# A change to a kernel

A Trainium2 kernel in raw Bass. Each change is traced through the code before it is run; then its result is given, and at the end why.

## The inputs

From the reference program:

~~~python
D_MODEL = 1024
BATCH = 1
SEQ = 512
DEPTH = 1
NORM_EPS = 1e-6
NEG_INF = -1e30
TOP_BONUS = 1e9
NUM_BUCKETS = 32
T5_MAX_DISTANCE = 128
NSA_HEADS = 8
NSA_KV_GROUPS = 2
NSA_HEAD_DIM = 64
CMP_LEN = 32
CMP_STRIDE = 16
SEL_BLOCK = 64
SEL_TOPK = 16
WINDOW = 512
NSA_Q_BLOCK = 128
NSA_WIDTH = NSA_HEADS * NSA_HEAD_DIM
NSA_KV_WIDTH = NSA_KV_GROUPS * NSA_HEAD_DIM
N_NSA_BRANCH = 3
GLA_HEADS = 4
GLA_KEY_DIM = 64
GLA_VAL_DIM = 128
GLA_GATE_RANK = 16
GLA_GATE_TAU = 16.0
GLA_CHUNK = 64
MOBA_HEADS = 8
MOBA_HEAD_DIM = 64
MOBA_BLOCK = 256
MOBA_TOPK = 3
MOBA_Q_BLOCK = 32
MOBA_WIDTH = MOBA_HEADS * MOBA_HEAD_DIM
N_BRANCHES = 3
FFN_HIDDEN = ((8 * D_MODEL + 3 * 256 - 1) // (3 * 256)) * 256
D_IN = sum(SPLIT_SIZES)
kernel_name = 'hybrid_nsa_gla_moba_block'
_drawn_inputs = setup_inputs
def setup_inputs(seed: int = 0) -> dict:
    key = jax.random.key(seed)
    ks = jax.random.split(key, 22)
    L, dk = DEPTH, NSA_HEAD_DIM
    def nrm(k, shape, scale):
        return jax.random.normal(k, shape, jnp.float32) * scale
    return {
        'x': nrm(ks[0], (BATCH, SEQ, D_MODEL), 1.0),
        'rel_bias': nrm(ks[1], (NUM_BUCKETS, NSA_HEADS + MOBA_HEADS), 0.2),
        'norm_mix_pre': 1.0 + nrm(ks[2], (L, D_MODEL), 0.02),
        'norm_mix_post': 1.0 + nrm(ks[3], (L, D_MODEL), 0.02),
        'norm_ffn_pre': 1.0 + nrm(ks[4], (L, D_MODEL), 0.02),
        'norm_ffn_post': 1.0 + nrm(ks[5], (L, D_MODEL), 0.02),
        'w_in': nrm(ks[6], (L, D_MODEL, D_IN), D_MODEL ** -0.5),
        'nsa_pe_k': nrm(ks[7], (L, CMP_LEN, dk), 0.1),
        'nsa_pe_v': nrm(ks[8], (L, CMP_LEN, dk), 0.1),
        'nsa_cmp_k_w1': nrm(ks[9], (L, CMP_LEN * dk, dk), (CMP_LEN * dk) ** -0.5),
        'nsa_cmp_k_w2': nrm(ks[10], (L, dk, dk), dk ** -0.5),
        'nsa_cmp_v_w1': nrm(ks[11], (L, CMP_LEN * dk, dk), (CMP_LEN * dk) ** -0.5),
        'nsa_cmp_v_w2': nrm(ks[12], (L, dk, dk), dk ** -0.5),
        'gla_gate_w2': nrm(ks[13], (L, GLA_GATE_RANK, GLA_HEADS * GLA_KEY_DIM), GLA_GATE_RANK ** -0.5),
        'gla_gate_b': nrm(ks[14], (L, GLA_HEADS * GLA_KEY_DIM), 0.1),
        'gla_norm': 1.0 + nrm(ks[15], (L, GLA_VAL_DIM), 0.02),
        'w_branch_a': nrm(ks[16], (L, NSA_WIDTH, D_MODEL), NSA_WIDTH ** -0.5),
        'w_branch_b': nrm(ks[17], (L, GLA_HEADS * GLA_VAL_DIM, D_MODEL), (GLA_HEADS * GLA_VAL_DIM) ** -0.5),
        'w_branch_c': nrm(ks[18], (L, MOBA_WIDTH, D_MODEL), MOBA_WIDTH ** -0.5),
        'w_out': nrm(ks[19], (L, D_MODEL, D_MODEL), D_MODEL ** -0.5),
        'w_ffn_in': nrm(ks[20], (L, D_MODEL, 2 * FFN_HIDDEN), D_MODEL ** -0.5),
        'w_ffn_out': nrm(ks[21], (L, FFN_HIDDEN, D_MODEL), FFN_HIDDEN ** -0.5),
    }
def setup_inputs(seed=0):
    import zlib
    import numpy as np
    out = dict(_drawn_inputs(seed))
    spreads = {}
    factors = {'norm_mix_post': 3.635,
     'norm_ffn_pre': 3.462,
     'norm_ffn_post': 16.234,
     'nsa_pe_k': 34.768,
     'gla_norm': 3.809,
     'rel_bias': 2.716,
     'nsa_pe_v': 4.48}
    for name, (base, spread) in spreads.items():
        noise = np.random.default_rng([zlib.crc32(name.encode()), seed]).standard_normal(out[name].shape)
        drawn = base * np.exp(spread * noise) if base else spread * noise
        out[name] = jnp.asarray(drawn.astype(out[name].dtype))
    for name, factor in factors.items():
        out[name] = (out[name] * factor).astype(out[name].dtype)
    return out
~~~

## The kernel

This version passes the check below. Parts that the changes do not touch are left out, as marked.

~~~python
from contextlib import ExitStack
import numpy as np
import concourse.bass as bass
from concourse import mybir
F32 = mybir.dt.float32
F32R = mybir.dt.float32r
BF16 = mybir.dt.bfloat16
U16 = mybir.dt.uint16
U8 = mybir.dt.uint8
ALU = mybir.AluOpType
ACT = mybir.ActivationFunctionType
AX = mybir.AxisListType
P = 128
SEQ, D = 512, 1024
NT = SEQ // P
KD = D // P
# ... lines 17 to 20 left out
CHUNK = 1024
RAW_SLOTS, SPLIT_SLOTS = 4, 2
# ... lines 23 to 29 stand in the diff
            + [("cq", j) for j in range(4)] + [("ck", j) for j in range(4)] + [("cv", j) for j in range(4)])
C_MERGE = len(STRAIGHT)
C_OUT = C_MERGE + 8 * 6
# ... lines 33 to 42 stand in the diff
SBUF_BASE = 16512
LEVELS = [64, 32, 16, 8, 4, 2, 1]
def single_bank_chunks():
    index, n = {}, 0
    for c, (kind, j) in enumerate(STRAIGHT):
        if kind in ("bv", "br", "nv", "cv"):
            continue
        if kind in ("w1k", "w1v") and j == 1:
            index[c] = n - 1
            continue
        index[c] = n
        n += 1
# ... lines 55 to 61 stand in the diff
NSA_UNITS = [(br, 4 * g + p, i) for p in range(4) for g in range(2) for i in TILE_ORDER for br in ("s", "w")]
# ... lines 63 to 69 stand in the diff
    with ctx:
        def sem(name):
            return ctx.enter_context(nc.semaphore(name))
        bank = [ctx.enter_context(nc.psum_tensor(f"bank{i}", [P, 512], F32)) for i in range(8)]
        def at(kib, name, shape, dt=F32):
            return nc.alloc_sbuf_tensor_at(name, shape, dt, offset=int(SBUF_BASE + kib * 1024))
        hh = at(0, "h_hi", [P, KD, SEQ], F32R)
        hl = at(16, "h_lo", [P, KD, SEQ], F32R)
        raw = at(32, "w_raw", [P, RAW_SLOTS, CHUNK])
        wh = at(48, "w_hi", [P, SPLIT_SLOTS, CHUNK], F32R)
        wl = at(56, "w_lo", [P, SPLIT_SLOTS, CHUNK], F32R)
        small = at(64, "small", [P, S_END])
        ident = at(67, "ident", [P, P])
        tri = at(67.5, "tri", [P, P])
        lmask = at(106, "lmask", [P, 8, P], U16)
        gate = at(69, "gate", [P, NT, 24])
        stat = at(69.5, "stat", [P, 96])
        minus_half = at(69.875, "minus_half", [P, 4])
        gsq = at(70, "gsq", [P, 512])
# ... lines 89 to 91 left out
        fullb = at(104, "fullb", [P, 2, 512])
        ghid = at(104, "ghid", [64, 6, P])
# ... lines 94 to 100 stand in the diff
        aqh = at(112, "aq_hi", [P, 4, SEQ], F32R)
# ... lines 102 to 110 left out
        gr = at(172, "gr", [P, NT, 512])
        gz = at(180, "gz", [P, 1024])
        zz = at(184, "zz", [P, 2, 1024])
# ... lines 114 to 120 stand in the diff
        sc = at(164, "sc", [P, 8, 512])
# ... lines 122 to 142 left out
        wpost = at(104, "wpost", [P, D])
        wfpre = at(108, "wfpre", [P, D])
# ... lines 145 to 147 left out
        wfpost = at(160, "wfpost", [P, D])
        act = at(72, "act", [P, NF, SEQ])
# ... lines 150 to 156 stand in the diff
        w_hi = sem("w_hi")
        w_lo_pool, w_lo_dve = sem("w_lo_pool"), sem("w_lo_dve")
        w_used = sem("w_used")
        const_ready, zeros_ready = sem("const_ready"), sem("zeros_ready")
# ... lines 161 to 166 stand in the diff
        tm_done, tm_exp = sem("tm_done"), sem("tm_exp")
        tm_free = [sem(f"tm_free{t}") for t in range(NT)]
# ... lines 169 to 175 stand in the diff
        ot_full = sem("ot_full")
        hid_u, hid_e, hid_ready, cmp_ready = sem("hid_u"), sem("hid_e"), sem("hid_ready"), sem("cmp_ready")
        cs_full, cs_sub, cs_exp, cs_prob, cs_tr, cs_T = (sem("cs_full"), sem("cs_sub"), sem("cs_exp"),
                                                         sem("cs_prob"), sem("cs_tr"), sem("cs_T"))
        bias_ready, s_full, s_max, s_exp = sem("bias_ready"), sem("s_full"), sem("s_max"), sem("s_exp")
# ... lines 181 to 199 left out
        def single_out(eng, c):
            eng.wait_ge(s_free[SINGLE[c] % 2], SINGLE[c] // 2 + 1)
# ... lines 202 to 206 left out
        def y_tile_done(eng, t):
            if t < NT - 1:
                eng.wait_ge(y_full, t + 1)
            else:
                eng.wait_ge(w_used, C_OUT + 8)
        def aux_full(eng, name):
            eng.wait_ge(aux_done, AUX_AT[name] + 1)
        def aux_out(eng, name):
# ... lines 215 to 220 stand in the diff
            return STRAIGHT.index((kind, j))
# ... lines 222 to 280 left out
        def compressed_scores(ve, link):
            for t in range(NT):
                ve.wait_ge(cs_full, t // 2 + 1)
                ins = ve.tensor_tensor(pcs[:, 8 * t:8 * t + 8, :], bank[6 + t // 2][:, 256 * (t % 2):256 * (t % 2) + 256]
# ... lines 285 to 300 left out
        def attention_dve(ve, link):
# ... lines 302 to 306 left out
            for u in range(STEPS):
                if u < len(UNITS):
                    n = P * (UNITS[u][2] + 1)
                    k, first, _ = head_of(u)
# ... lines 311 to 315 left out
                    ve.tensor_tensor_reduce(sc[:, u % 8, 0:n], score_bank(u)[:, 0:n], fullb[:, k % 2, 512 - n:512],
                                            -1.0, 3e38, ALU.add, ALU.min, ast[:, u % 8, 0:1]).then_inc(s_max, 1)
                    if first and k + 1 < 16:
# ... lines 319 to 325 stand in the diff
                    if br == "m":
# ... lines 327 to 415 left out
        def _(sp):
# ... lines 417 to 423 stand in the diff
                    lo_split(sp, c - RAW_SLOTS)
                sp.dma_start(raw[:, c % RAW_SLOTS, :], wpack[c, :, :]).then_inc(w_in[c % RAW_SLOTS], 16)
            first = C_MERGE + 2 * RAW_SLOTS
            for c in range(first):
# ... lines 428 to 435 stand in the diff
                    sp.wait_ge(w_lo_dve, i * RAW_SLOTS + (c - RAW_SLOTS + 1 - C_MERGE))
                    sp.dma_start(raw[:, c % RAW_SLOTS, :],
                                 wpack[bass.ds(i * RAW_SLOTS + c, 1), :, :].rearrange("o p n -> (o p) n")
# ... lines 439 to 445 stand in the diff
            sp.wait_ge(stored, 16 * NT)
        @block.gpsimd
        def _(pool):
            pool.memset(ident[:, :], 0.0).then_inc(zeros_ready, 1)
# ... lines 450 to 496 left out
        def _(sa):
            sa.dma_start(onehot[:, :].bitcast(U16), onehot_d[:, :]).then_inc(onehot_in, 16)
            sa.dma_start(lmask[:, :, :], mask_d[:, :, :]).then_inc(mask_in, 16)
            def hi(c):
                s, b = c % RAW_SLOTS, c % SPLIT_SLOTS
                n = WIDTH.get(STRAIGHT[c][0], CHUNK) if c < C_MERGE else CHUNK
                landed(sa, s, c // RAW_SLOTS)
# ... lines 504 to 509 stand in the diff
                ps = bank[i % 8]
                if i < 2:
                    for k in range(2):
                        ins = sa.activation(cmpb[:, 2 * i + k].rearrange("p h n -> p n h"),
                                            ps[:, 256 * k:256 * k + 256].rearrange("p (n h) -> p n h", h=8),
                                            ACT.Copy)
                else:
# ... lines 517 to 533 stand in the diff
            for c in range(C_MERGE):
                kind, j = STRAIGHT[c]
                hi(c + 2)
                ps = single_bank(c) if c in SINGLE else None
# ... lines 538 to 546 stand in the diff
                    sa.activation(gk[:, 512 * j:512 * j + 512], ps[:, :], ACT.Copy).then_inc(done, 1)
                elif kind in ("kc", "vc"):
                    kv = 0 if kind == "kc" else 1
                    sa.activation(kxh[:, kv, 0:16, 0:31],
                                  ps[:, 0:496].rearrange("p (n l) -> p l n", l=16), ACT.Copy).then_inc(s_hi, 1)
# ... lines 552 to 557 left out
                elif kind in ("aq", "cq"):
                    sa.activation((aqh if kind == "aq" else cqh)[:, j, :], ps[:, :], ACT.Copy,
                                  scale=0.125).then_inc(s_hi, 1)
# ... lines 561 to 570 left out
                elif kind == "nv" and j == 1:
                    for t in range(NT):
                        tile_done(sa, c, 2, t)
                        sa.activation(av[:, t, :], bank[t][:, 0:256], ACT.Copy).then_inc(tm_free[t], 1)
                elif kind == "cv" and j == 3:
# ... lines 576 to 582 stand in the diff
                    sa.wait_ge(softplus, 1)
# ... lines 584 to 615 stand in the diff
                                      ACT.Copy, scale=small[:, S_GNORM:S_GNORM + 1]).then_inc(ot_hi, 1)
                    sa.wait_ge(hid_u, 1)
                    sa.activation(ghid[:, 3, :], ghid[:, 2, :], ACT.Exp, scale=-1.0).then_inc(hid_e, 1)
# ... lines 619 to 699 left out
        def _(ve):
            chain = [0]
            def link(ins):
                chain[0] += 1
                ins.then_inc(dchain, 1)
                ve.wait_ge(dchain, chain[0])
# ... lines 706 to 715 left out
            for t in range(2):
                ve.wait_ge(x_in[t], 16)
                link(ve.tensor_tensor_reduce(gv[:, 2 * t:2 * t + 2, :].rearrange("p a b -> p (a b)"), xs[:, t, :],
                                             xs[:, t, :], 1.0, 0.0, ALU.mult, ALU.add, stat[:, 12 + t:13 + t]))
# ... lines 720 to 733 stand in the diff
                ve.tensor_tensor(wl[:, b, :], raw[:, c % RAW_SLOTS, :], wh[:, b, :].bitcast(F32),
                                 ALU.subtract).then_inc(w_lo_dve, 1)
            def gla_sub(l):
                s = LEVELS[l]
                z, b = level_view(zz[:, l % 2, :], s), level_view(bT[:, :], s)
                n = 512 // s
                if l == 0:
                    ve.wait_ge(ls_ready, 1)
                    aux_out(ve, "bT1")
                    aux_out(ve, "bT0")
                if l >= 2:
                    aux_full(ve, f"lv{l - 2}_3")
                ref = b[:, :, 0, s - 1:s].broadcast_to([P, n, s])
                ve.tensor_tensor(z[:, :, 0, :], ref, b[:, :, 0, :], ALU.subtract).then_inc(e_ready, 1)
                ve.tensor_tensor(z[:, :, 1, :], b[:, :, 1, :], ref, ALU.subtract).then_inc(e_ready, 1)
            def gla_mul(l):
                s = LEVELS[l]
                z = level_view(zz[:, l % 2, :], s)
                ve.wait_ge(ex_ready, l + 1)
                if l == 0:
                    single_out(ve, slot_of("bq", 1))
                    single_out(ve, slot_of("bk", 0))
                    single_out(ve, slot_of("bk", 1))
                ve.tensor_tensor(z[:, :, 0, :], z[:, :, 0, :], level_view(gk[:, :], s)[:, :, 0, :],
                                 ALU.mult).then_inc(z_ready, 1)
                ve.tensor_tensor(z[:, :, 1, :], z[:, :, 1, :], level_view(gq[:, :], s)[:, :, 1, :],
                                 ALU.mult).then_inc(z_ready, 1)
            def gla_pick(l):
                for t in range(NT):
                    aux_full(ve, f"lv{l}_{t}")
                    if l == 0 and t == 0:
                        ve.wait_ge(mask_in, 16)
                        ve.wait_ge(const_ready, 3)
                    if l > 0:
                        aux_out(ve, f"lv{l - 1}_{t}")
                    ve.copy_predicated(attnT[:, t, :, :], lmask[:, l:l + 1, :].broadcast_to([P, 4, P]),
                                       aux_bank(f"lv{l}_{t}")[:, :].rearrange("p (h c) -> p h c", h=4)
                                       ).then_inc(aux_free[AUX_AT[f"lv{l}_{t}"] % 2], 1)
            def silu_r(t):
                ve.wait_ge(tm_exp, t + 1)
                link(ve.tensor_scalar(gr[:, t, :], gr[:, t, :], 1.0, None, ALU.add))
                link(ve.reciprocal(gr[:, t, :], gr[:, t, :]))
                ve.tensor_tensor(gr[:, t, :], gr[:, t, :], bank[t][:, :], ALU.mult).then_inc(tm_free[t], 1)
            for c in range(C_MERGE):
# ... lines 778 to 791 stand in the diff
                    ve.wait_ge(pe_col, kv + 1)
# ... lines 793 to 808 left out
                elif kind in ("ks", "kw", "aq", "cq", "ck"):
# ... lines 810 to 814 left out
                    ve.scalar_tensor_tensor(out=l_[:, k, :], in0=ps[:, :],
                                            scalar=0.125 if kind in ("aq", "cq") else 1.0,
# ... lines 817 to 825 stand in the diff
                                         aux_bank(f"z{k}")[:, :].rearrange("p (t n) -> p t n", t=2),
                                         small[:, S_GB:S_GB + 256].unsqueeze(1).broadcast_to([P, 2, 256]),
                                         ALU.add).then_inc(aux_free[AUX_AT[f"z{k}"] % 2], 1)
                    ve.wait_ge(softplus, 3)
                    aux_out(ve, "z0")
# ... lines 831 to 844 stand in the diff
                    gla_pick(7)
# ... lines 846 to 855 stand in the diff
                        if t == 0:
                            ve.tensor_copy(state[:, :, :], ps_s).then_inc(aux_free[AUX_AT["s0"] % 2], 1)
# ... lines 858 to 874 left out
                    for h in range(4):
                        ins = ve.scalar_tensor_tensor(out=gr[:, t, P * h:P * h + P], in0=ps_o[:, P * h:P * h + P],
# ... lines 877 to 883 stand in the diff
                                                in0=bank[t][:, :].rearrange("p (h c) -> p h c", h=4),
                                                scalar=small[:, S_GNORM:S_GNORM + 1],
                                                in1=obh[:, :, P * t:P * t + P].bitcast(F32), op0=ALU.mult,
                                                op1=ALU.subtract).then_inc(tm_free[t], 1)
# ... lines 888 to 893 left out
                    ve.wait_ge(hid_e, 1)
# ... lines 895 to 901 stand in the diff
                        link(ve.tensor_copy(ckh[64 * g:64 * g + 64, :], ps_c[0:64, 32 * g:32 * g + 32]))
# ... lines 903 to 1022 left out
        def _(te):
# ... lines 1024 to 1029 left out
            def three(out, lh, ll, rh, rl, start, stop):
                mm(out, ll, rh, start=start, stop=False, skip_group_check=True)
                mm(out, lh, rl, start=False, stop=False, skip_group_check=True)
                return mm(out, lh, rh, start=False, stop=stop, skip_group_check=True)
            def feature_major(out, b, k0=0, nk=KD, xh=hh, xl=hl):
                for k in range(nk):
                    last = three(out, wh[:, b, k * P:k * P + P], wl[:, b, k * P:k * P + P], xh[:, k, :], xl[:, k, :],
                                 k == 0, k == nk - 1)
                return last
# ... lines 1039 to 1041 left out
            for i in range(10):
# ... lines 1043 to 1049 left out
                else:
                    for k in range(32):
                        d = P - (32 * (i - 2) + k) + D0
                        last = mm(bank[i % 8][:, 16 * k:16 * k + 16], onehot[:, d:d + P], rel3[:, :],
# ... lines 1054 to 1064 stand in the diff
                if n >= 2:
                    te.wait_ge(aux_free[n % 2], n // 2)
                else:
                    te.wait_ge(h_lo, 8)
            def level(l):
                for t in range(NT):
                    name = f"lv{l}_{t}"
                    aux_free_for(name)
                    if l < 7:
                        te.wait_ge(z_ready, 2 * l + 2)
                    for h in (0, 2, 1, 3):
                        b, p = 64 * (h % 2), h // 2
                        if h == 1:
                            other_rows(last)
                        cols = slice(512 * p + P * t, 512 * p + P * t + P)
                        kk = zz[b:b + 64, l % 2, cols] if l < 7 else gk[b:b + 64, cols]
                        qq = zz[b:b + 64, l % 2, cols] if l < 7 else gq[b:b + 64, cols]
                        last = mm(aux_bank(name)[:, P * h:P * h + P], kk, qq, start=True, stop=True)
                    last.then_inc(aux_done, 1)
            def token_major(c):
# ... lines 1085 to 1087 left out
                for t in range(NT):
# ... lines 1089 to 1091 left out
                    for k in range(nk):
                        cols = slice(k * width, k * width + width)
# ... lines 1094 to 1099 left out
            def chunk(c):
                kind, j = STRAIGHT[c]
# ... lines 1102 to 1119 stand in the diff
                    kv = 0 if kind == "w1k" else 1
                    ps = single_bank(c)
# ... lines 1122 to 1133 left out
                else:
                    last = feature_major(single_bank(c)[:, :], b)
# ... lines 1136 to 1150 stand in the diff
                            aux_free_for(name)
                        last = mm(aux_bank(name)[:, 256 * (t % 2):256 * (t % 2) + 256], gsq[0:16, t * P:t * P + P],
# ... lines 1153 to 1159 stand in the diff
                        for t in range(NT):
# ... lines 1161 to 1169 stand in the diff
                        for t in range(2 * k, 2 * k + 2):
                            for p in range(2):
# ... lines 1172 to 1179 stand in the diff
                    te.wait_ge(tm_free[t], 1)
# ... lines 1181 to 1197 left out
                    if t < 3:
                        aux_free_for(f"s{t}")
                        for p in range(2):
                            last = mm(aux_bank(f"s{t}")[:, 256 * p:256 * p + 256],
# ... lines 1202 to 1215 stand in the diff
                    mm(ps[0:64, 0:64], small[0:64, S_CK2:S_CK2 + 64], ghid[:, 5, 0:64], start=True, stop=True)
                    mm(ps[0:64, 64:128], ghid[:, 5, 64:128], small[0:64, S_CV2:S_CV2 + 64], start=True,
                       stop=True).then_inc(aux_done, 1)
# ... lines 1219 to 1224 left out
            with te.Fori(0, 4) as i:
                for s in range(6):
                    c = C_MERGE + 2 * s
# ... lines 1228 to 1234 stand in the diff
                    if s % 3 == 0:
# ... lines 1236 to 1242 stand in the diff
                half, q = m // 4, m % 4
# ... lines 1244 to 1247 left out
                for t in range(NT):
                    for k in range(2):
                        kk = 2 * q + k
                        cols = slice(512 * k, 512 * k + 512)
# ... lines 1252 to 1265 left out
            with te.Fori(0, NF // 2) as i:
                for f in range(2):
                    te.wait_ge(f_free, i * 2 + f + 1)
                    for part in range(2):
                        c = C_FIN + 2 * f + part
                        te.wait_ge(w_hi, i * 4 + c + 1)
# ... lines 1272 to 1282 stand in the diff
                lo_split(te, C_FOUT + k)
# ... lines 1284 to 1318 left out
def distance_onehot():
    d = np.arange(D_TABLE) - D0
    table = np.zeros((97, D_TABLE), np.uint16)
    for k in range(3):
        cols = np.nonzero(d >= 0)[0]
# ... lines 1324 to 1330 left out
def pack_weights(a):
    w, out = a["w_in"][0], []
    packed = np.zeros((N_CHUNKS, P, CHUNK), np.float32)
    def tiles(m):
# ... lines 1335 to 1343 stand in the diff
            out.append(tiles(np.concatenate([w[:, 64 * j:64 * j + 64], w[:, 64 * (j + 4):64 * (j + 4) + 64]], 1)))
        elif kind in ("bv", "br", "cv"):
# ... lines 1346 to 1372 left out
def pack_small(a):
# ... lines 1374 to 1379 left out
    for g in range(2):
        s[64 * g:64 * g + 64, S_PEK:S_PEK + 32] = a["nsa_pe_k"][0].T
# ... lines 1382 to 1394 stand in the diff
    nc = bacc.Bacc("TRN2", target_bir_lowering=False, num_devices=1)
    args = [nc.dram_tensor(n, v.shape, mybir.dt.from_np(v.dtype), kind="ExternalInput").ap()
            for n, v in arrays.items()]
    args.append(nc.dram_tensor("x_out", (1, SEQ, D), F32, kind="ExternalOutput").ap())
    program(nc, *args)
    return run_bass_kernel_spmd(nc, [arrays], core_ids=[0]).results[0]["x_out"]
~~~

## The check

Each version is built for the chip and then run in the instruction-level simulator with its race detector on. The run must end, and the outputs must be finite and agree with the reference within bounds. A version can fail by a data race, a semaphore race, a deadlock, NaN or inf, wrong values, a read of memory that it has not written, or a refusal by the build. The simulator fills memory that was never written with NaN and refuses most reads of bytes that still belong to an earlier tile.

## Change 1, to the kernel above

~~~diff
--- before.py
+++ after.py
@@ -23,7 +23,7 @@
 A_Q, A_KC, A_VC, A_KS, A_VS, A_KW, A_VW, A_G = 0, 512, 640, 768, 896, 1024, 1152, 1280
 B_Q, B_K, B_V, B_R, B_LR = 1304, 1560, 1816, 2328, 2840
 C_Q, C_K, C_V, M_G = 2856, 3368, 3880, 4392
-STRAIGHT = ([("ag", 0), ("blr", 0), ("bq", 0), ("bq", 1), ("bk", 0), ("bk", 1)]
+STRAIGHT = ([("agl", 0), ("bq", 0), ("bq", 1), ("bk", 0), ("bk", 1)]
             + [("bv", j) for j in range(4)] + [("br", j) for j in range(4)]
             + [("kc", 0), ("vc", 0), ("w1k", 0), ("w1k", 1), ("w1v", 0), ("w1v", 1), ("ks", 0), ("kw", 0)]
             + [("nv", 0), ("nv", 1)] + [("aq", j) for j in range(4)]
@@ -33,10 +33,10 @@
 C_FIN = C_OUT + 8
 C_FOUT = C_FIN + 2 * NF
 N_CHUNKS = C_FOUT + NF
-WIDTH = {"ag": KD * 24, "blr": KD * 16}
+WIDTH = {"agl": KD * 64}
 FIRST_MOBA = STRAIGHT.index(("cq", 0))
 CMP_BACK = FIRST_MOBA + 3
-S_GNORM, S_GB, S_W2, S_REL, S_PEK, S_PEV, S_CK2, S_CV2, S_END = 0, 1, 257, 513, 529, 561, 593, 657, 721
+S_GNORM, S_GB, S_W2, S_REL, S_PEK, S_PEV, S_CK2, S_CV2, S_PRE, S_END = 0, 1, 257, 513, 529, 561, 593, 657, 721, 729
 D0, D_TABLE = 544, 1056
 GELU_1 = 2 * (2 / np.pi) ** 0.5
 GELU_3 = GELU_1 * 0.044715
@@ -55,7 +55,7 @@
     return index
 SINGLE = single_bank_chunks()
 TM_USE = {"bv": 0, "br": 1, "ot": 2, "nv": 3, "cv": 4}
-AUX = (["lrT", "z0", "z1", "bT0", "bT1"] + [f"lv{l}_{t}" for l in range(8) for t in range(NT)]
+AUX = (["gates", "z0", "z1", "bT0", "bT1"] + [f"lv{l}_{t}" for l in range(8) for t in range(NT)]
        + ["kd0", "kd1", "o0", "s0", "o1", "s1", "o2", "s2", "o3", "cmp"])
 AUX_AT = {name: i for i, name in enumerate(AUX)}
 TILE_ORDER = (3, 0, 2, 1)
@@ -63,7 +63,7 @@
 MOBA_UNITS = [("m", h, i) for h in range(8) for i in TILE_ORDER]
 UNITS = NSA_UNITS + MOBA_UNITS
 N_NSA = len(NSA_UNITS)
-T_LAG, PV_LAG = 5, 7
+T_LAG, PV_LAG = 6, 8
 STEPS = len(UNITS) + PV_LAG + 2
 def program(nc, wpack, small_d, rows_d, onehot_d, mask_d, x_d, out_d):
     ctx = ExitStack()
@@ -94,7 +94,6 @@
         cmpb = at(108, "cmpb", [P, NT, 8, 32])
         xs = at(112, "xs", [P, NT, D])
         onehot = at(128, "onehot", [97, D_TABLE], BF16)
-        wpre = at(131, "wpre", [P, D])
         rel3 = at(136, "rel3", [97, 16], BF16)
         relb = at(136.25, "relb", [96, 3, 16], BF16)
         relr = at(136.5, "relr", [96, 2, 16])
@@ -114,7 +113,6 @@
         bT = at(192, "bT", [P, 1024])
         attnT = at(196, "attnT", [P, NT, 4, P])
         state = at(204, "state", [P, 2, 256])
-        lr = at(206, "lr", [P, NT, 16])
         ebl = at(206.5, "ebl", [P, 8])
         pcs = at(188, "pcs", [P, NT * 8, 32])
         pcT = at(192, "pcT", [P, NT, 256])
@@ -150,7 +148,7 @@
         ash = at(116, "as_hi", [P, 2, SEQ], F32R)
         asl = at(120, "as_lo", [P, 2, SEQ], F32R)
         silu = at(124, "silu", [P, 2, SEQ])
-        small_in, onehot_in, mask_in, wpre_in = sem("small_in"), sem("onehot_in"), sem("mask_in"), sem("wpre_in")
+        small_in, onehot_in, mask_in = sem("small_in"), sem("onehot_in"), sem("mask_in")
         x_in = [sem(f"x_in{t}") for t in range(NT)]
         xr_in, posts_in, wfpost_in, stored = sem("xr_in"), sem("posts_in"), sem("wfpost_in"), sem("stored")
         w_in = [sem(f"w_in{s}") for s in range(RAW_SLOTS)]
@@ -161,6 +159,7 @@
         dchain = sem("dchain")
         rel_ready, table_full, table_out = sem("rel_ready"), sem("table_full"), sem("table_out")
         sq_act, ms_ready, rstd_ready, xn_ready = sem("sq_act"), sem("ms_ready"), sem("rstd_ready"), sem("xn_ready")
+        xn_act = sem("xn_act")
         xT_full, h_hi, h_lo = sem("xT_full"), sem("h_hi"), sem("h_lo")
         s_free = [sem("s_free4"), sem("s_free5")]
         s_hi = sem("s_hi")
@@ -169,7 +168,7 @@
         aux_done = sem("aux_done")
         aux_free = [sem("aux_free6"), sem("aux_free7")]
         gate_ready, pe_col = sem("gate_ready"), sem("pe_col")
-        lr_ready, softplus, ls_ready = sem("lr_ready"), sem("softplus"), sem("ls_ready")
+        softplus, ls_ready = sem("softplus"), sem("ls_ready")
         e_ready, ex_ready, z_ready = sem("e_ready"), sem("ex_ready"), sem("z_ready")
         kd_ready, o_sq, o_ms, o_rstd = sem("kd_ready"), sem("o_sq"), sem("o_ms"), sem("o_rstd")
         state_ready, o_ready, ot_hi = sem("state_ready"), sem("o_ready"), sem("ot_hi")
@@ -215,6 +214,8 @@
             eng.wait_ge(aux_free[AUX_AT[name] % 2], AUX_AT[name] // 2 + 1)
         def aux_bank(name):
             return bank[6 + AUX_AT[name] % 2]
+        def input_bank(k):
+            return bank[(k + 4) % 8]
         def single_bank(c):
             return bank[4 + SINGLE[c] % 2]
         def slot_of(kind, j=0):
@@ -319,7 +320,7 @@
                         if k > 0:
                             ve.wait_ge(s_max, u)
                         full_bias(k + 1)
-                v = u - 1
+                v = u - 2
                 if 0 <= v < len(UNITS):
                     br, h, i = UNITS[v]
                     ve.wait_ge(s_exp, v + 1)
@@ -417,7 +418,6 @@
             sp.dma_start(small[:, :], small_d[:, :]).then_inc(small_in, 16)
             for t in range(NT):
                 sp.dma_start(xs[:, t, :], x_d[t * P:(t + 1) * P, :]).then_inc(x_in[t], 16)
-            sp.dma_start(wpre[:, :], rows_d[0, :, :]).then_inc(wpre_in, 16)
             def fetch(c):
                 if c >= RAW_SLOTS:
                     sp.wait_ge(w_hi, c - RAW_SLOTS + 1)
@@ -428,8 +428,8 @@
                 fetch(c)
             sp.wait_ge(s_max, len(UNITS))
             sp.dma_start(xr[:, :, :], x_d.rearrange("(t p) d -> p t d", p=P)).then_inc(xr_in, 16)
-            sp.dma_start(wpost[:, :], rows_d[1, :, :]).then_inc(posts_in, 16)
-            sp.dma_start(wfpre[:, :], rows_d[2, :, :]).then_inc(posts_in, 16)
+            sp.dma_start(wpost[:, :], rows_d[0, :, :]).then_inc(posts_in, 16)
+            sp.dma_start(wfpre[:, :], rows_d[1, :, :]).then_inc(posts_in, 16)
             with sp.Fori(0, (N_CHUNKS - first) // RAW_SLOTS) as i:
                 for j in range(RAW_SLOTS):
                     c = first + j
@@ -439,7 +439,7 @@
                                  ).then_inc(w_in[c % RAW_SLOTS], 16)
             for c in range(first + (N_CHUNKS - first) // RAW_SLOTS * RAW_SLOTS, N_CHUNKS):
                 fetch(c)
-            sp.dma_start(wfpost[:, :], rows_d[3, :, :]).then_inc(wfpost_in, 16)
+            sp.dma_start(wfpost[:, :], rows_d[2, :, :]).then_inc(wfpost_in, 16)
             for t in range(NT):
                 sp.wait_ge(out_ready, t + 1)
                 sp.dma_start(out_d[0, t * P:(t + 1) * P, :], x1[:, t, :]).then_inc(stored, 16)
@@ -504,6 +504,12 @@
                 if c >= SPLIT_SLOTS:
                     sa.wait_ge(w_used, c - SPLIT_SLOTS + 1)
                 sa.activation(wh[:, b, 0:n], raw[:, s, 0:n], ACT.Copy).then_inc(w_hi, 1)
+            for t in (2, 3):
+                sa.wait_ge(x_in[t], 16)
+                if t == 3:
+                    sa.wait_ge(sq_act, 1)
+                sa.activation(gr[:, 0:2, :].rearrange("p a b -> p (a b)"), xs[:, t, :], ACT.Square,
+                              accum_out=stat[:, 12 + t:13 + t]).then_inc(sq_act, 1)
             sa.wait_ge(small_in, 16)
             for i in range(10):
                 sa.wait_ge(table_full, i + 1)
@@ -517,17 +523,14 @@
                     ins = sa.activation(band[:, :, 32 * (i - 2):32 * (i - 1)].rearrange("p h c -> p c h"),
                                         ps[:, :].rearrange("p (c h) -> p c h", h=16), ACT.Copy)
                 ins.then_inc(table_out, 1)
-                if i in (4, 6):
-                    t = i // 2
-                    sa.wait_ge(x_in[t], 16)
-                    sa.activation(gr[:, 0:2, :].rearrange("p a b -> p (a b)"), xs[:, t, :], ACT.Square,
-                                  accum_out=stat[:, 12 + t:13 + t]).then_inc(sq_act, 1)
-                    sa.wait_ge(sq_act, t - 1)
+            sa.wait_ge(rstd_ready, 1)
+            sa.activation(xs[:, 1, :], xs[:, 1, :], ACT.Copy, scale=stat[:, 5:6]).then_inc(xn_act, 1)
             hi(0)
             hi(1)
             for k in range(KD):
                 sa.wait_ge(xT_full, k + 1)
-                sa.activation(hh[:, k, :], bank[k][:, :], ACT.Copy).then_inc(h_hi, 1)
+                sa.activation(hh[:, k, :], input_bank(k)[:, :], ACT.Copy,
+                              scale=small[:, S_PRE + k:S_PRE + k + 1]).then_inc(h_hi, 1)
             def prep_exp(l):
                 sa.wait_ge(e_ready, 2 * l + 2)
                 sa.activation(zz[:, l % 2, :], zz[:, l % 2, :], ACT.Exp).then_inc(ex_ready, 1)
@@ -538,9 +541,9 @@
                 done = s_free[SINGLE[c] % 2] if c in SINGLE else None
                 if c in SINGLE:
                     sa.wait_ge(w_used, c + 1)
-                if kind == "ag":
-                    sa.activation(gate[:, :, :].rearrange("p t g -> p (t g)"), ps[:, 0:96], ACT.Exp,
-                                  scale=-1.0).then_inc(done, 1)
+                if kind == "agl":
+                    sa.activation(gsq[32:56, :], ps[32:56, :], ACT.Exp, scale=-1.0)
+                    sa.activation(gsq[0:16, :], ps[0:16, :], ACT.Copy).then_inc(done, 1)
                 elif kind == "bq":
                     sa.activation(gq[:, 512 * j:512 * j + 512], ps[:, :], ACT.Copy, scale=0.125).then_inc(done, 1)
                 elif kind == "bk":
@@ -576,7 +579,7 @@
                     for t in range(NT):
                         tile_done(sa, c, 3, t)
                         sa.activation(cv[:, t, :], bank[t][:, :], ACT.Copy).then_inc(tm_free[t], 1)
-                if c == 3:
+                if c == 2:
                     aux_out(sa, "z0")
                     aux_out(sa, "z1")
                     sa.activation(zz[:, 0, :], gz[:, :], ACT.Abs).then_inc(softplus, 1)
@@ -584,32 +587,32 @@
                     sa.activation(zz[:, 0, :], zz[:, 0, :], ACT.Exp, scale=-1.0).then_inc(softplus, 1)
                     sa.wait_ge(softplus, 2)
                     sa.activation(zz[:, 0, :], zz[:, 0, :], ACT.Ln, bias=1.0).then_inc(softplus, 1)
-                if c == 5:
+                if c == 4:
                     for p in range(2):
                         aux_full(sa, f"bT{p}")
                         sa.activation(bT[:, 512 * p:512 * p + 512], aux_bank(f"bT{p}")[:, :],
                                       ACT.Copy).then_inc(aux_free[AUX_AT[f"bT{p}"] % 2], 1)
-                if 6 <= c < 13:
-                    prep_exp(c - 6)
-                if c == 14:
+                if 5 <= c < 12:
+                    prep_exp(c - 5)
+                if c == 13:
                     sa.wait_ge(e_ready, 15)
                     sa.activation(zz[:, 0, :], zz[:, 0, :], ACT.Exp).then_inc(ex_ready, 1)
                     aux_full(sa, "lv5_3")
                     sa.activation(zz[:, 1, :], bT[:, :], ACT.Exp).then_inc(ex_ready, 1)
                     sa.activation(ebl[:, :], bT[:, :].rearrange("p (n c) -> p n c", c=P)[:, :, P - 1],
                                   ACT.Exp).then_inc(ex_ready, 1)
-                if c == 15:
+                if c == 14:
                     for k in range(2):
                         aux_full(sa, f"kd{k}")
                         sa.activation(gz[:, 512 * k:512 * k + 512], aux_bank(f"kd{k}")[:, :],
                                       ACT.Copy).then_inc(aux_free[AUX_AT[f"kd{k}"] % 2], 1)
-                if 16 <= c < 20:
-                    t = c - 16
+                if 15 <= c < 19:
+                    t = c - 15
                     aux_full(sa, f"o{t}")
                     if t > 0:
                         sa.wait_ge(o_ms, t)
                     sa.activation(gsq[:, :], aux_bank(f"o{t}")[:, :], ACT.Square).then_inc(o_sq, 1)
-                if c == 20:
+                if c == 19:
                     for t in range(NT):
                         sa.wait_ge(ot_full, t + 1)
                         sa.activation(obh[:, :, P * t:P * t + P], bank[t][:, :].rearrange("p (h c) -> p h c", h=4),
@@ -720,14 +723,13 @@
             ve.wait_ge(sq_act, 2)
             ve.tensor_scalar(stat[:, 0:4], stat[:, 12:16], 1.0 / D, EPS, ALU.mult, ALU.add).then_inc(ms_ready, 1)
             ve.wait_ge(rstd_ready, 1)
-            ve.wait_ge(wpre_in, 16)
-            for t in range(NT):
-                ve.scalar_tensor_tensor(out=xs[:, t, :], in0=xs[:, t, :], scalar=stat[:, 4 + t:5 + t],
-                                        in1=wpre[:, :], op0=ALU.mult, op1=ALU.mult).then_inc(xn_ready, 1)
+            for t in (0, 2, 3):
+                ve.tensor_scalar(xs[:, t, :], xs[:, t, :], stat[:, 4 + t:5 + t], None, ALU.mult).then_inc(xn_ready, 1)
             for k in range(KD):
                 ve.wait_ge(h_hi, k + 1)
-                ve.tensor_tensor(hl[:, k, :], bank[k][:, :], hh[:, k, :].bitcast(F32),
-                                 ALU.subtract).then_inc(h_lo, 1)
+                ve.scalar_tensor_tensor(out=hl[:, k, :], in0=input_bank(k)[:, :], scalar=small[:, S_PRE + k:S_PRE + k + 1],
+                                        in1=hh[:, k, :].bitcast(F32), op0=ALU.mult,
+                                        op1=ALU.subtract).then_inc(h_lo, 1)
             def lo(c):
                 b = c % SPLIT_SLOTS
                 ve.wait_ge(w_hi, c + 1)
@@ -778,14 +780,12 @@
                 kind, j = STRAIGHT[c]
                 ps = single_bank(c) if c in SINGLE else None
                 done = s_free[SINGLE[c] % 2] if c in SINGLE else None
-                if kind == "ag":
-                    single_out(ve, c)
+                if kind == "agl":
+                    aux_full(ve, "gates")
                     g2 = gate[:, :, :].rearrange("p t g -> p (t g)")
-                    link(ve.tensor_scalar(g2, g2, 1.0, None, ALU.add))
+                    ve.tensor_scalar(g2, aux_bank("gates")[:, 0:96], 1.0, None, ALU.add).then_inc(aux_free[0], 1)
+                    aux_out(ve, "gates")
                     ve.reciprocal(g2, g2).then_inc(gate_ready, 1)
-                elif kind == "blr":
-                    ve.wait_ge(w_used, c + 1)
-                    ve.tensor_copy(lr[:, :, :], ps[:, 0:64].rearrange("p (t r) -> p t r", t=NT)).then_inc(done, 1)
                 elif kind in ("kc", "vc"):
                     kv = 0 if kind == "kc" else 1
                     ve.wait_ge(w_used, c + 1)
@@ -817,9 +817,6 @@
                                             in1=h_[:, k, :].bitcast(F32), op0=ALU.mult,
                                             op1=ALU.subtract).then_inc(done, 1)
                 if c == 2:
-                    aux_full(ve, "lrT")
-                    ve.tensor_copy(gsq[0:16, :], aux_bank("lrT")[0:16, :]).then_inc(aux_free[0], 1)
-                if c == 3:
                     for k in range(2):
                         aux_full(ve, f"z{k}")
                         ve.tensor_tensor(gz[:, 512 * k:512 * k + 512].rearrange("p (t n) -> p t n", t=2),
@@ -831,14 +828,14 @@
                     aux_out(ve, "z1")
                     ve.scalar_tensor_tensor(out=gz[:, :], in0=gz[:, :], scalar=0.0, in1=zz[:, 0, :], op0=ALU.min,
                                             op1=ALU.subtract).then_inc(ls_ready, 1)
-                if 6 <= c < 13:
-                    gla_sub(c - 6)
-                    if c > 6:
-                        gla_pick(c - 7)
-                    gla_mul(c - 6)
+                if 5 <= c < 12:
+                    gla_sub(c - 5)
+                    if c > 5:
+                        gla_pick(c - 6)
+                    gla_mul(c - 5)
+                if c == 12:
+                    gla_pick(6)
                 if c == 13:
-                    gla_pick(6)
-                if c == 14:
                     b3 = bT[:, :].rearrange("p (n c) -> p n c", c=P)
                     ve.tensor_tensor(zz[:, 0, :].rearrange("p (n c) -> p n c", c=P),
                                      b3[:, :, P - 1:P].broadcast_to([P, 8, P]), b3, ALU.subtract).then_inc(e_ready, 1)
@@ -846,10 +843,10 @@
                     ve.wait_ge(ex_ready, 10)
                     ve.tensor_tensor(zz[:, 0, :], zz[:, 0, :], gk[:, :], ALU.mult).then_inc(kd_ready, 1)
                     ve.tensor_tensor(zz[:, 1, :], zz[:, 1, :], gq[:, :], ALU.mult).then_inc(kd_ready, 1)
-                if 13 <= c < 17:
-                    silu_r(c - 13)
-                if 16 <= c < 20:
-                    t = c - 16
+                if 12 <= c < 16:
+                    silu_r(c - 12)
+                if 15 <= c < 19:
+                    t = c - 15
                     if t < 3:
                         aux_full(ve, f"s{t}")
                         ps_s = aux_bank(f"s{t}")[:, :].rearrange("p (a n) -> p a n", a=2)
@@ -877,7 +874,7 @@
                                                       scalar=stat[:, 32 + 4 * t + h:33 + 4 * t + h],
                                                       in1=gr[:, t, P * h:P * h + P], op0=ALU.mult, op1=ALU.mult)
                     ins.then_inc(aux_free[AUX_AT[f"o{t}"] % 2], 1)
-                if c == 20:
+                if c == 19:
                     for t in range(NT):
                         ve.wait_ge(ot_hi, t + 1)
                         ve.scalar_tensor_tensor(out=obl[:, :, P * t:P * t + P],
@@ -895,7 +892,7 @@
                     link(ve.tensor_scalar(ghid[:, 3, :], ghid[:, 3, :], 1.0, None, ALU.add))
                     link(ve.reciprocal(ghid[:, 3, :], ghid[:, 3, :]))
                     ve.tensor_tensor(ghid[:, 5, :], ghid[:, 3, :], ghid[:, 0, :], ALU.mult).then_inc(hid_ready, 1)
-                if c == 21:
+                if c == 20:
                     aux_full(ve, "cmp")
                     ps_c = aux_bank("cmp")
                     for g in range(2):
@@ -1054,11 +1051,12 @@
                                   start=True, stop=True)
                 last.then_inc(table_full, 1)
             te.wait_ge(const_ready, 1)
-            te.wait_ge(xn_ready, 4)
+            te.wait_ge(xn_ready, 3)
+            te.wait_ge(xn_act, 1)
             te.wait_ge(table_out, 10)
             for k in range(KD):
                 for t in range(NT):
-                    last = te.transpose(bank[k][:, t * P:t * P + P], xs[:, t, k * P:k * P + P], ident[:, :])
+                    last = te.transpose(input_bank(k)[:, t * P:t * P + P], xs[:, t, k * P:k * P + P], ident[:, :])
                 last.then_inc(xT_full, 1)
             def aux_free_for(name):
                 n = AUX_AT[name]
@@ -1102,18 +1100,15 @@
                 b = c % 2
                 te.wait_ge(w_hi, c + 1)
                 lo_split(te, c)
-                if c == 0:
-                    te.wait_ge(h_lo, KD)
                 if c in SINGLE and not (kind in ("w1k", "w1v") and j == 1):
                     n = SINGLE[c]
                     if n >= 2:
                         te.wait_ge(s_free[n % 2], n // 2)
-                if kind in ("ag", "blr"):
-                    ps, w = single_bank(c), 24 if kind == "ag" else 16
-                    for t in range(NT):
-                        for k in range(KD):
-                            last = three(ps[:, w * t:w * t + w], hh[:, k, t * P:t * P + P], hl[:, k, t * P:t * P + P],
-                                         wh[:, b, w * k:w * k + w], wl[:, b, w * k:w * k + w], k == 0, k == KD - 1)
+                if kind == "agl":
+                    for k in range(KD):
+                        te.wait_ge(h_lo, k + 1)
+                        last = three(single_bank(c)[0:64, :], wh[:, b, 64 * k:64 * k + 64],
+                                     wl[:, b, 64 * k:64 * k + 64], hh[:, k, :], hl[:, k, :], k == 0, k == KD - 1)
                 elif kind in ("bv", "br", "nv", "cv"):
                     last = token_major(c)
                 elif kind in ("w1k", "w1v"):
@@ -1136,15 +1131,15 @@
                 last.then_inc(w_used, 1)
             for c in range(C_MERGE):
                 chunk(c)
+                if c == 0:
+                    te.wait_ge(const_ready, 2)
+                    single_out(te, 0)
+                    aux_free_for("gates")
+                    for t in range(NT):
+                        last = te.transpose(aux_bank("gates")[:, 24 * t:24 * t + 24],
+                                            gsq[32:56, t * P:t * P + P], ident[32:56, 32:56])
+                    last.then_inc(aux_done, 1)
                 if c == 2:
-                    te.wait_ge(const_ready, 2)
-                    single_out(te, 1)
-                    aux_free_for("lrT")
-                    for t in range(NT):
-                        last = te.transpose(aux_bank("lrT")[0:16, t * P:t * P + P], lr[:, t, :], ident[:, :])
-                    last.then_inc(aux_done, 1)
-                if c == 3:
-                    aux_out(te, "lrT")
                     for t in range(NT):
                         name = f"z{t // 2}"
                         if t % 2 == 0:
@@ -1153,7 +1148,7 @@
                                   small[0:16, S_W2:S_W2 + 256], start=True, stop=True)
                         if t % 2 == 1:
                             last.then_inc(aux_done, 1)
-                if c == 5:
+                if c == 4:
                     te.wait_ge(ls_ready, 1)
                     for p in range(2):
                         aux_free_for(f"bT{p}")
@@ -1161,9 +1156,9 @@
                             last = mm(aux_bank(f"bT{p}")[:, t * P:t * P + P], gz[:, 256 * t + P * p:256 * t + P * p + P],
                                       tri[:, :], start=True, stop=True)
                         last.then_inc(aux_done, 1)
-                if 7 <= c < 15:
-                    level(c - 7)
-                if c == 15:
+                if 6 <= c < 14:
+                    level(c - 6)
+                if c == 14:
                     te.wait_ge(kd_ready, 1)
                     for k in range(2):
                         aux_free_for(f"kd{k}")
@@ -1172,8 +1167,8 @@
                                 last = te.transpose(aux_bank(f"kd{k}")[:, 256 * (t % 2) + P * p:256 * (t % 2) + P * p + P],
                                                     zz[:, 0, 512 * p + P * t:512 * p + P * t + P], ident[:, :])
                         last.then_inc(aux_done, 1)
-                if 16 <= c < 20:
-                    t = c - 16
+                if 15 <= c < 19:
+                    t = c - 15
                     aux_free_for(f"o{t}")
                     aux_out(te, f"lv7_{t}")
                     te.wait_ge(kd_ready, 2)
@@ -1202,14 +1197,14 @@
                                       gz[:, 256 * t + P * p:256 * t + P * p + P], gv[:, t, 256 * p:256 * p + 256],
                                       start=True, stop=True)
                         last.then_inc(aux_done, 1)
-                if c == 20:
+                if c == 19:
                     for t in range(NT):
                         te.wait_ge(tm_free[t], TM_USE["ot"])
                         aux_out(te, f"o{t}")
                         for h in range(4):
                             last = te.transpose(bank[t][:, P * h:P * h + P], gr[:, t, P * h:P * h + P], ident[:, :])
                         last.then_inc(ot_full, 1)
-                if c == 21:
+                if c == 20:
                     te.wait_ge(hid_ready, 1)
                     aux_free_for("cmp")
                     ps = aux_bank("cmp")
@@ -1228,7 +1223,7 @@
                     te.wait_ge(d_free, i * 6 + s + 1)
                     te.wait_ge(w_hi, i * 12 + c + 1)
                     te.wait_ge(w_lo_dve, i * 12 + c + 1 - C_MERGE)
-                    feature_major(bank[s % 2][:, :], 0).then_inc(w_used, 1)
+                    feature_major(bank[s % 2][:, :], c % 2).then_inc(w_used, 1)
                     te.wait_ge(w_hi, i * 12 + c + 2)
                     te.wait_ge(w_lo_dve, i * 12 + c + 2 - C_MERGE)
                     xh, xl = branch[s % 3]
@@ -1236,7 +1231,7 @@
                         te.wait_ge(head_lo, 8)
                     if s % 3 == 2:
                         te.wait_ge(head_lo, 16)
-                    feature_major(bank[2 + s % 2][:, :], 1, nk=4, xh=xh, xl=xl).then_inc(w_used, 1)
+                    feature_major(bank[2 + s % 2][:, :], (c + 1) % 2, nk=4, xh=xh, xl=xl).then_inc(w_used, 1)
             te.wait_ge(d_ml, 8)
             for m in range(8):
                 c = C_OUT + m
@@ -1272,11 +1267,11 @@
                         te.wait_ge(w_lo_dve, i * 4 + c + 1 - C_MERGE)
                         feature_major(bank[2 * f + part][:, :], c % 2).then_inc(w_used, 1)
             def down(k, t, start, stop):
-                b = k % 2
+                b, bw = k % 2, (C_FOUT + k) % 2
                 for half in range(2):
                     cols = slice(512 * half, 512 * half + 512)
                     last = three(bank[4 * half + t][:, :], ash[:, b, t * P:t * P + P], asl[:, b, t * P:t * P + P],
-                                 wh[:, b, cols], wl[:, b, cols], start, stop)
+                                 wh[:, bw, cols], wl[:, bw, cols], start, stop)
                 return last
             for k in range(2):
                 te.wait_ge(w_hi, C_FOUT + k + 1)
@@ -1335,9 +1330,12 @@
         k, n = m.shape
         return m.reshape(k // P, P, n).transpose(1, 0, 2).reshape(P, k // P * n)
     cols = {"bq": (B_Q, P), "bk": (B_K, P), "kc": (A_KC, P), "vc": (A_VC, P), "ks": (A_KS, P), "kw": (A_KW, P),
-            "cq": (C_Q, P), "ck": (C_K, P), "ag": (A_G, 24), "blr": (B_LR, 16)}
+            "cq": (C_Q, P), "ck": (C_K, P), }
     for kind, j in STRAIGHT:
-        if kind in cols:
+        if kind == "agl":
+            gap = np.zeros((D, 16), np.float32)
+            out.append(tiles(np.concatenate([w[:, B_LR:B_LR + 16], gap, w[:, A_G:A_G + 24], gap[:, :8]], 1)))
+        elif kind in cols:
             at, n = cols[kind]
             out.append(tiles(w[:, at + n * j:at + n * j + n]))
         elif kind == "aq":
@@ -1382,13 +1380,14 @@
         s[64 * g:64 * g + 64, S_PEV:S_PEV + 32] = a["nsa_pe_v"][0].T
     s[0:64, S_CK2:S_CK2 + 64] = a["nsa_cmp_k_w2"][0]
     s[0:64, S_CV2:S_CV2 + 64] = a["nsa_cmp_v_w2"][0]
+    s[:, S_PRE:S_PRE + KD] = a["norm_mix_pre"][0].reshape(KD, P).T
     return s
 def kernel(**inputs):
     import concourse.bacc as bacc
     from concourse.bass_utils import run_bass_kernel_spmd
     a = {k: np.asarray(v) for k, v in inputs.items()}
     rows = np.stack([np.broadcast_to(a[n][0], (P, D)) for n in
-                     ("norm_mix_pre", "norm_mix_post", "norm_ffn_pre", "norm_ffn_post")])
+                     ("norm_mix_post", "norm_ffn_pre", "norm_ffn_post")])
     arrays = {"wpack": pack_weights(a), "small_params": pack_small(a), "norm_rows": np.ascontiguousarray(rows),
               "distance_onehot": distance_onehot(), "level_masks": level_masks(),
               "x_in": np.ascontiguousarray(a["x"][0])}
~~~

### Trace

1. Hunks in order.
- `STRAIGHT`: `ag` and `blr` become one chunk `agl`, with `WIDTH` 512. `S_PRE` = 721, `S_END` = 729.
- `AUX[0]` is renamed `gates`. Lags go 5/7 to 6/8.
- `wpre`, `lr`, `wpre_in` and `lr_ready` go. `xn_act` and `input_bank(k)` arrive.
- DVE attention handles `v = u - 2`. SP row indices drop by one.
- ScalarE: both Squares move before the table loop, ScalarE scales `xs[:, 1]`, and `hh` takes a per-feature scale.
- `agl` evacuation writes `gsq[32:56]` and `gsq[0:16]`. Numeric `c` tests drop by one on ScalarE, DVE and TensorE.
- DVE: three row scalings, `hl` with a scale, gates read from PSUM.
- TensorE: new waits, `agl` product, gate transposes, parity-dependent weight slots.
- Host: packing of `agl`, `S_PRE` and three norm rows.

2. Chunk numbers. The old list has 6+8+8+2+4+12 = 40 entries, the new one 39. NF is 2816/128 = 22, so C_MERGE, C_OUT, C_FIN, C_FOUT and N_CHUNKS are 39, 87, 95, 139 and 161. The base is now odd. Does each TensorE read use the slot that `b = c % SPLIT_SLOTS` filled?
- Merge s=0, i=0: c=39, `c % 2` = 1, and its partner 40 uses 0. s=5, i=3: c = 39+10+36 = 85, slot 1, and the static expression 49 % 2 is also 1.
- FFN-in uses `c % 2` with a trip of 4 chunks.
- Down: k=0 is chunk 139, `bw` = 1, while `ash` keeps `k % 2`. These agree.
- The slot line of the output projection, and the ScalarE and DVE loop bodies after the merge, are left out.

3. SP prefetch: `first` = 47, (161-47)//4 = 28 trips reach 158, and chunks 159 and 160 remain. Each trip advances four chunks, so `c % RAW_SLOTS` is constant per j. The earlier figures were 48, 28 and 2 left, the same shape.

4. `small` holds 729*4 = 2916 bytes, against 3072 up to `ident`. `s[:, 721:729]` is `norm_mix_pre.reshape(8,128).T`, so element (p, k) is feature 128k+p, the row of `hh[:, k]`. ScalarE reads it after `sa.wait_ge(small_in, 16)`. DVE reads it after `h_hi`, which ScalarE posts later than that wait. Ordered.

5. Statistics. ScalarE writes `gr[:, 0:2]` for t=2, then waits `sq_act` 1 before t=3 rewrites it. DVE waits 2 before using `stat[:, 12:16]`. Can ScalarE, held on `x_in[3]` before the tables, form a cycle? The `x_in` DMAs come from SP with only `small` ahead, so no. DVE's squares for t=0,1 are linked, so `xs[:, 1]` is no longer being read when `rstd_ready` allows ScalarE to rewrite it in place. ScalarE uses `stat[:, 5:6]`, which is 4+t for t=1. DVE handles 0, 2 and 3. TensorE waits `xn_ready` 3 and `xn_act` 1, exactly the increments made.

6. Transposes go to banks 4,5,6,7,0,1,2,3 after `table_out` 10. ScalarE and DVE both use `input_bank(k)`. DVE computes x*w - hh, the residue of the scaled rounding. `agl` writes bank 4. At k=0 it waits `h_lo` 1, posted after DVE read bank 4, and DVE waited `h_hi` 1. Are later operands covered? At k=3 it waits 4, and at k=7 it waits 8. While it writes bank 4, the drains read banks 5 to 7 and 0 to 3. No shared bank. Chunk 1 (bank 5) and `gates` (bank 6) come after `h_lo` 8.

7. `agl` layout: 16 low-rank columns, 16 zeros, 24 gate columns, 8 zeros, giving 64. `tiles` makes 8*64 = 512 columns, and TensorE slices `64*k`. Output rows 0:16 are the low-rank input and 32:56 the gates. ScalarE writes from partitions 0 and 32, both quadrant starts. The single increment is on the second activation. The Trainium skill states that the ScalarE queue is strict FIFO, with one following the other.

8. Gates. `single_out(te, 0)` is `s_free4 >= 1`. `ident[32:56, 32:56]` is a 24x24 identity on the same partitions as `gsq[32:56]`. Output [128, 24] at 24t matches `gate[p, t, g]`, giving 96 columns for `[:, 0:96]`. Row tile 32 writes bank 6. Could another row tile write that bank concurrently, which the Trainium skill's PSUM page calls a collision? The next bank-6 writer is `z1`, n=2, waiting `aux_free[0] >= 1`, which DVE posts after reading the transposes. Closed.

9. DVE in-place chain: `tensor_scalar` writes `g2` and increments `aux_free[0]`, then `aux_out(ve, "gates")` waits for 1 before `reciprocal`. The next increment of that semaphore, for `z1`, is later on DVE. The wait has one possible source. The VectorE page's warning about same-engine reads is met by this wait.

10. `z` products read `gsq[0:16]`, with `aux_out(te, "lrT")` gone. ScalarE now writes those rows, and TensorE already waited on that write at c=0. ScalarE overwrites `gsq` at c=15 only after `aux_full(o0)`, posted far later on TensorE. Closed.

11. SINGLE: `agl` 0, `bq` 1,2, `bk` 3,4, `kc` 5, `vc` 6, `w1k` 7, `w1v` 8, `ks` 9, `kw` 10, `aq` 11 to 14, `cq` 15 to 18, `ck` 19 to 22. Chunk 2 waits `s_free4 >= 1` from `agl`. Chunk 3 waits `s_free5 >= 1` from `bq0`. `agl` gives one increment, as each use needs.

12. Shifted work: `z` and softplus at 2, `bT` at 4, subtraction 5 to 11, `level` 6 to 13, `kd` 14, outputs 15 to 18, `ot` 19, compressed result 20. At c=2, DVE waits `softplus` 3 from ScalarE's c=2, after `hi(4)` needing `w_used` 3, available before TensorE's `z`. At c=7, `gla_sub(2)` waits `lv0_3`, issued after TensorE chunk 6, whose weights ScalarE split at c=4. At the end, `silu_r(3)` at 15 waits the `tm_exp` of `br`, whose last chunk is 12. Distances to the kinds are unchanged. Pool's per-chunk lines are left out.

13. Attention lags. `sc` has 8 slots. TensorE transposes unit w at step w+6, after DVE handles it at w+2, and unit w+8 reuses the slot at w+8. Two steps remain and no cycle forms: DVE step u depends on TensorE step u-2, which depends on DVE step u-4. Does `v` reach the last unit? STEPS is units+10, so yes. The PV work is also one step later, keeping its two-step distance from the transposes. If a statistic in `ast` outlives eight steps it could be overwritten, but its read lines are left out. DVE's own writes to it at `v` also moved one step, keeping that relative distance.

14. Host rows: post, FFN pre and FFN post at 0, 1 and 2, matching the three SP reads. No printed line reads `wpre` or `lr` afterwards.

15. No printed fault follows. The riskiest new access is `agl` writing bank 4 while the input drain is unfinished, closed by `te.wait_ge(h_lo, k + 1)` and the bank rotation. The odd chunk base is next, closed on TensorE by the three slot edits. Remaining doubt lies in omitted loop bodies and in `ast` lifetime. The forecast is that the version should pass.

Verdict before the run: it passes the check (chance of passing: 79 in 100).

### Result

The version passed the check.

## Why change 1 passed

A near version failed with a data race:

~~~text
PsumBankConflict: PSUM bank conflict (core 0): Activation READ(bank4) and the earlier PE WRITE(bank4) both use PSUM bank 4, partitions 0-31, and nothing orders them: the earlier instruction is PE instruction #423 and engine Activation is only synchronized with PE instructions through #404.
Prior Instruction I-3925 :  PE Matmult wait:S[h_lo]>=3 out=[dt.float32@bank4_set:[[512, 64], [1, 512]]] in=[dt.float32r@h_hi_49_set+1024:[[4096, 128], [1, 512]], dt.float32r@w_lo_53_set+128:[[2048, 128], [1, 64]]] start_tensor_calc=False stop_tensor_calc=False tile_size=(128, 64) tile_position=(0, 0) 
[cut]
~~~

From that version to this one:

~~~diff
--- before.py
+++ after.py
@@ -215,4 +215,6 @@
         def aux_bank(name):
             return bank[6 + AUX_AT[name] % 2]
+        def input_bank(k):
+            return bank[(k + 4) % 8]
         def single_bank(c):
             return bank[4 + SINGLE[c] % 2]
@@ -528,5 +530,5 @@
             for k in range(KD):
                 sa.wait_ge(xT_full, k + 1)
-                sa.activation(hh[:, k, :], bank[k][:, :], ACT.Copy,
+                sa.activation(hh[:, k, :], input_bank(k)[:, :], ACT.Copy,
                               scale=small[:, S_PRE + k:S_PRE + k + 1]).then_inc(h_hi, 1)
             def prep_exp(l):
@@ -726,5 +728,5 @@
             for k in range(KD):
                 ve.wait_ge(h_hi, k + 1)
-                ve.scalar_tensor_tensor(out=hl[:, k, :], in0=bank[k][:, :], scalar=small[:, S_PRE + k:S_PRE + k + 1],
+                ve.scalar_tensor_tensor(out=hl[:, k, :], in0=input_bank(k)[:, :], scalar=small[:, S_PRE + k:S_PRE + k + 1],
                                         in1=hh[:, k, :].bitcast(F32), op0=ALU.mult,
                                         op1=ALU.subtract).then_inc(h_lo, 1)
@@ -1055,5 +1057,5 @@
             for k in range(KD):
                 for t in range(NT):
-                    last = te.transpose(bank[k][:, t * P:t * P + P], xs[:, t, k * P:k * P + P], ident[:, :])
+                    last = te.transpose(input_bank(k)[:, t * P:t * P + P], xs[:, t, k * P:k * P + P], ident[:, :])
                 last.then_inc(xT_full, 1)
             def aux_free_for(name):
~~~

The place most likely to break is the `agl` product in bank 4. It now starts as soon as part of `h` is split: `te.wait_ge(h_lo, k + 1)` replaces the old wait for all of `KD`. The input drain is still reading PSUM then. The kernel stays right because `return bank[(k + 4) % 8]` puts k=0 in bank 4. `h_lo` reaches 1 only after the DVE has read `input_bank(0)`, and the DVE first waited for the ScalarE read through `h_hi`. So the first `agl` write follows both reads. Later drains use banks 5, 6, 7, 0, 1, 2 and 3.

The near version used `bank[k]`, so bank 4 held k=4. Its message names a PE write with `wait:S[h_lo]>=3`, `h_hi` offset 1024 = 2*512 and weight offset 128 = 2*64. That is the k=2 product. It wrote bank 4 with nothing ordering it against the Activation read of bank 4, likely the `hh` copy for k=4. `h_lo` at 3 covers only k=0 to 2.

The rule comes from the message, and the Trainium skill's PSUM page agrees: two engines on one bank and quadrant need an order between them. The near version's effect on a chip was not run.

The trace in hindsight. The forecast was right. Step 6 decided it, naming the bank rotation, both readers and the `h_lo` wait.

In step 13's slot chain, TensorE step u-2 transposes unit u-8, which the DVE handles at u-6. "keeping that relative distance" holds for the gap from DVE handling to the transposes, which stays 4, but the gap to reuse of the slot falls from 7 to 6, which the step does not say.

Step 7 rested the single increment on FIFO order, which the skill page states for the queue, not for completion; the simulator accepted it and a chip run is not shown. Steps 2, 12 and 13 left open the output projection slot, the loop bodies, Pool's lines and `ast`; the pass settles these for the checker only.

To carry over. When a wait for a whole drain is split into one wait per slice, check which slice sits in the PSUM bank that the early consumer writes, and that the first wait covers every engine's read of that bank.
